# Two-layer transformer trunk with dense and mixture-of-experts feed-forward layers

A Trainium2 kernel in Tile, and a series of changes to it. Each change is traced through the code, then its result is given.

The kernel keeps 256 tokens of width 1024 in `h` and runs a forgetting-attention layer with a dense feed-forward part, then a stick-breaking attention layer with a routed mixture of eight experts. Weights arrive by DMA into `raw` tiles; `split` makes a rounded part `whi` on the ScalarE and the remainder `wlo` on the VectorE, and `mm3` sums three TensorE products in PSUM. Experts run in pairs: `one_hot` builds a selection matrix, `gather` collects tokens with matmuls, and `combine` adds the gated result to `h`; an `If` block repeats the work for experts with more than 128 tokens. Every tile belongs to a tag with a fixed number of slots, and the recorded reads and writes of tiles give the waits between engines and the release of slots.

## The inputs

The reference program's inputs, by name, type and shape:

~~~text
x: float32 [1, 256, 1024]
p: float32 [2, 1, 256, 256]
attn_norm: float32 [2, 1024]
ffn_norm: float32 [2, 1024]
w_in_a: float32 [1, 1024, 3088]
b_f: float32 [1, 16]
w_o_a: float32 [1, 1024, 1024]
kv_norm: float32 [1024]
w_kv: float32 [1024, 2048]
w_q_b: float32 [1, 1024, 1024]
w_o_b: float32 [1, 1024, 1024]
w_gu_dense: float32 [1, 1024, 5632]
w_down_dense: float32 [1, 2816, 1024]
router_w: float32 [1, 1024, 8]
router_b: float32 [1, 8]
w_gu_moe: float32 [1, 8, 1024, 7168]
w_down_moe: float32 [1, 8, 3584, 1024]
w_ple_proj: float32 [2, 256, 1024]
w_ple_gate: float32 [2, 1024, 1024]
final_norm: float32 [1024]
~~~

## The kernel

This version passes the check below.

~~~python
import math
from contextlib import ExitStack, nullcontext
import concourse.bass as bass
import concourse.tile as tile
from concourse import bass_utils, mybir
from concourse.masks import make_identity
from concourse._compat import with_exitstack
F32 = mybir.dt.float32
F32R = mybir.dt.float32r
BF16 = mybir.dt.bfloat16
I32 = mybir.dt.int32
AF = mybir.ActivationFunctionType
ALU = mybir.AluOpType
AX = mybir.AxisListType
P = 128
S = 256
NT = S // P
D = 1024
KT = D // P
HD = 64
NH = D // HD
NPAIR = NH // 2
DPLE = 256
F = 2816
FE = 3584
NE = 8
EPS = 1e-6
NEG = -1.0e30
PC = 2048
GA0, GA1, GF0, GF1, GKV = range(5)
NRAW = 10
NSPLIT = 4
SLO = 1
QEND = 3
QPER = 2
WAT = (4, 6, 8, 10, 11, 13, 15, 15)
@with_exitstack
def trunk_kernel(
    ctx: ExitStack,
    tc: tile.TileContext,
    x: bass.AP,
    p: bass.AP,
    attn_norm: bass.AP,
    ffn_norm: bass.AP,
    w_in_a: bass.AP,
    b_f: bass.AP,
    w_o_a: bass.AP,
    kv_norm: bass.AP,
    w_kv: bass.AP,
    w_q_b: bass.AP,
    w_o_b: bass.AP,
    w_gu_dense: bass.AP,
    w_down_dense: bass.AP,
    router_w: bass.AP,
    router_b: bass.AP,
    w_gu_moe: bass.AP,
    w_down_moe: bass.AP,
    w_ple_proj: bass.AP,
    w_ple_gate: bass.AP,
    final_norm: bass.AP,
    out: bass.AP,
    dbg=None,
):
    nc = tc.nc
    pe, act, dve, pool, sp = nc.tensor, nc.scalar, nc.vector, nc.gpsimd, nc.sync
    PSUM = bass.MemoryType.PSUM
    def dump(name, ap):
        if dbg is not None and name in dbg:
            pool.dma_start(out=dbg[name], in_=ap)
    const = ctx.enter_context(tc.tile_pool(name="const", bufs=1))
    small = ctx.enter_context(tc.tile_pool(name="small", bufs=4))
    wpool = ctx.enter_context(tc.tile_pool(name="wpool", bufs=NSPLIT))
    tpool = ctx.enter_context(tc.tile_pool(name="tpool", bufs=2))
    def rows(w):
        return w.rearrange("(n p) c -> p n c", p=P)
    h = const.tile([P, NT, D], F32, name="h")
    grow = const.tile([P, P], F32, name="grow")
    pool.memset(grow, 0.0)
    sp.dma_start(out=h[:, 0, :], in_=x[0, 0:P, :])
    sp.dma_start(out=grow[0:2 * KT, :], in_=attn_norm.rearrange("l (k p) -> (l k) p", p=P))
    sp.dma_start(out=h[:, 1, :], in_=x[0, P:S, :])
    fraw = wpool.tile([P, KT, NH], F32, name="raw", bufs=NRAW)
    act.dma_start(out=fraw, in_=rows(w_in_a[0])[:, :, 3 * D:3 * D + NH])
    bf_col = const.tile([NH, 1], F32, name="bf_col")
    act.dma_start(out=bf_col, in_=b_f[0].rearrange("(h o) -> h o", o=1))
    act.preload_act_table_set("natural_log_exp_and_others")
    ident = const.tile([P, P], F32, name="ident")
    make_identity(nc, ident)
    identr = const.tile([NH, NH], F32R, name="identr")
    dve.tensor_copy(out=identr, in_=ident[0:NH, 0:NH])
    identb = const.tile([P, P], BF16, name="identb")
    dve.tensor_copy(out=identb, in_=ident)
    def masked(where, name, keep, mult_p, step, body, fill, dt=F32):
        m = where.tile([P, P], dt, name=name)
        pool.memset(m, body)
        pool.affine_select(out=m, in_=m, pattern=[[step, P]], compare_op=keep, fill=fill, base=0,
                           channel_multiplier=mult_p)
        return m
    before = masked(const, "before", ALU.is_gt, -1, 1, 1.0, 0.0, BF16)
    onesb = const.tile([P, P], BF16, name="onesb")
    pool.memset(onesb, 1.0)
    mhalf = const.tile([P, 1], F32, name="mhalf")
    pool.memset(mhalf, -0.5)
    gT = const.tile([P, 5, KT], F32, name="gT")
    ring = {"more": None, "at": 0}
    def load(*srcs):
        n = srcs[0].shape[1]
        ring["at"] = (ring["at"] + 1) % (NRAW + 1)
        if ring["more"] is not None and ring["at"] == 0:
            raw = ring["more"].tile([P, PC], F32, name="more")
        else:
            raw = wpool.tile([P, PC], F32, name="raw", bufs=NRAW)
        rv = raw.rearrange("p (n c) -> p n c", n=n)
        c0 = 0
        for s in srcs:
            sp.dma_start(out=rv[:, :, c0:c0 + s.shape[2]], in_=s)
            c0 += s.shape[2]
        return raw, n
    def split(piece):
        raw, n = piece
        half = PC // 2
        got = []
        for j in range(2):
            src = raw[:, j * half:(j + 1) * half]
            hi = wpool.tile([P, half], F32R, name="whi")
            lo = wpool.tile([P, half], F32R, name="wlo")
            ring["split"] = act.activation(out=hi, in_=src, func=AF.Copy).ins
            dve.tensor_tensor(out=lo, in0=src, in1=hi.bitcast(F32), op=ALU.subtract)
            got += [(hi[:, i * PC // n:(i + 1) * PC // n], lo[:, i * PC // n:(i + 1) * PC // n]) for i in range(n // 2)]
        return got
    def piece(*srcs):
        return split(load(*srcs))
    def mm3(ps, ahi, alo, bhi, blo, start, stop):
        pe.matmul(ps, lhsT=ahi, rhs=bhi, start=start, stop=False)
        pe.matmul(ps, lhsT=ahi, rhs=blo, start=False, stop=False)
        pe.matmul(ps, lhsT=alo, rhs=bhi, start=False, stop=stop)
    def inv_rms(ms):
        rs = small.tile([P, 1], F32, name="rs")
        pool.tensor_scalar(rs, ms, EPS, None, op0=ALU.add)
        pool.tensor_tensor(out=rs, in0=rs, in1=mhalf, op=ALU.pow)
        return rs
    def rstd(src, sq, late=False):
        ms = small.tile([P, 1], F32, name="ms")
        ins = act.activation(out=sq, in_=src, func=AF.Square, scale=1.0 / math.sqrt(D), accum_out=ms)
        if late:
            tc.keep_in_program_order(ins)
        return inv_rms(ms)
    def rstd_row(rs, bank):
        rp = bank()
        for tt in range(NT):
            pe.transpose(out=rp[:, tt * P:(tt + 1) * P], in_=rs[tt].broadcast_to([P, P]), identity=ident)
        row = tpool.tile([P, S], F32, name="row", bufs=1)
        act.activation(out=row, in_=rp[:, 0:S], func=AF.Copy)
        return row
    def aT_tile():
        return tpool.tile([P, KT, S], F32R, name="aThi"), tpool.tile([P, KT, S], F32R, name="aTlo")
    def transposed(src, bank):
        pts = []
        for k2 in range(KT // 2):
            pt = bank().rearrange("p (a b) -> p a b", a=2)
            pts.append(pt)
            for kk in range(2):
                k = 2 * k2 + kk
                for tt in range(NT):
                    pe.transpose(out=pt[:, kk, tt * P:(tt + 1) * P], in_=src[:, tt, k * P:(k + 1) * P], identity=ident)
        return pts
    def gained(pts, g):
        hi, lo = aT_tile()
        for k2, pt in enumerate(pts):
            if g is None:
                ks = slice(2 * k2, 2 * k2 + 2)
                act.activation(out=hi[:, ks, :], in_=pt, func=AF.Copy)
                dve.tensor_tensor(out=lo[:, ks, :], in0=pt, in1=hi[:, ks, :].bitcast(F32), op=ALU.subtract)
                continue
            for k in (2 * k2, 2 * k2 + 1):
                act.activation(out=hi[:, k, :], in_=pt[:, k % 2, :], func=AF.Copy, scale=gT[:, g, k:k + 1])
            for k in (2 * k2, 2 * k2 + 1):
                dve.scalar_tensor_tensor(out=lo[:, k, :], in0=pt[:, k % 2, :], scalar=gT[:, g, k:k + 1],
                                         in1=hi[:, k, :].bitcast(F32), op0=ALU.mult, op1=ALU.subtract)
        return hi, lo
    def cols(w, c0, q):
        return rows(w)[:, 4 * q:4 * q + 4, c0:c0 + 512]
    def gemm_T(aT, pieces, bank, apart=False):
        ahi, alo = aT
        ps = [bank() for _ in range(NT)]
        for q in range(2):
            w = pieces(q)
            order = [(kk, tt) for kk in range(4) for tt in range(NT)]
            if apart and q == 1:
                order.sort(key=lambda t: t[1])
            for kk, tt in order:
                k = 4 * q + kk
                t = slice(tt * P, (tt + 1) * P)
                mm3(ps[tt], ahi[:, k, t], alo[:, k, t], *w[kk], k == 0, k == KT - 1)
        return ps
    def gemm_W_steps(aT, w, c0, bank, ps):
        ahi, alo = aT
        ps += [bank().rearrange("p (a b) -> p a b", a=2) for _ in range(2)]
        for q in range(2):
            wp = piece(cols(w, c0, q))
            for kk in range(4):
                k = 4 * q + kk
                whi, wlo = wp[kk]
                for f in range(4):
                    fs = slice(f * P, (f + 1) * P)
                    mm3(ps[f // 2][:, f % 2, :], whi[:, fs], wlo[:, fs], ahi[:, k, :], alo[:, k, :],
                        k == 0 and f % 2 == 0, k == KT - 1 and f % 2 == 1)
                yield
    def gemm_W(aT, w, c0, bank):
        ps = []
        for _ in gemm_W_steps(aT, w, c0, bank, ps):
            pass
        return ps
    def accumulate(ps, wp, a, first, last):
        order = [(j, hf) for j in range(len(a)) for hf in range(2)]
        if last:
            order.sort(key=lambda t: t[1])
        for j, hf in order:
            c = slice(hf * 512, (hf + 1) * 512)
            for tt in range(NT):
                t = slice(tt * P, (tt + 1) * P)
                mm3(ps[tt][hf], a[j][0][:, t], a[j][1][:, t], wp[j][0][:, c], wp[j][1][:, c],
                    first and j == 0, last and j == len(a) - 1)
    def add_residual(ps, rs=None):
        for hf in range(2):
            for tt in range(NT):
                c = slice(hf * 512, (hf + 1) * 512)
                if rs is None:
                    dve.tensor_tensor(out=h[:, tt, c], in0=ps[tt][hf], in1=h[:, tt, c], op=ALU.add)
                else:
                    dve.scalar_tensor_tensor(out=h[:, tt, c], in0=ps[tt][hf], scalar=rs[tt], in1=h[:, tt, c],
                                             op0=ALU.mult, op1=ALU.add)
    def ple_load(i):
        pin = wpool.tile([P, NT, DPLE], F32, name="raw", bufs=NRAW)
        sp.dma_start(out=pin, in_=p[i, 0].rearrange("(n q) d -> q n d", q=P))
        return pin
    def ple_turn(pin, bank):
        both = wpool.tile([P, 2, 2, S], F32R, name="raw", bufs=NRAW)
        phi, plo = both[:, 0], both[:, 1]
        pt = bank().rearrange("p (a b) -> p a b", a=2)
        for k in range(2):
            for tt in range(NT):
                pe.transpose(out=pt[:, k, tt * P:(tt + 1) * P], in_=pin[:, tt, k * P:(k + 1) * P], identity=ident)
        act.activation(out=phi, in_=pt, func=AF.Copy)
        dve.tensor_tensor(out=plo, in0=pt, in1=phi.bitcast(F32), op=ALU.subtract)
        return phi, plo
    def ple_product(i, parts, pp, bank):
        phi, plo = parts
        w = piece(rows(w_ple_proj[i]))
        for hf in range(2):
            c = slice(hf * 512, (hf + 1) * 512)
            for tt in range(NT):
                t = slice(tt * P, (tt + 1) * P)
                ps = bank()
                for k in range(2):
                    mm3(ps, phi[:, k, t], plo[:, k, t], w[k][0][:, c], w[k][1][:, c], k == 0, k == 1)
                act.activation(out=pp[:, tt, c], in_=ps, func=AF.Copy)
            yield
    def ple_add(hf, tt, ps, pp, sg, dst):
        c = slice(hf * 512, (hf + 1) * 512)
        act.activation(out=sg, in_=ps, func=AF.Sigmoid)
        dve.tensor_tensor(out=sg, in0=sg, in1=pp[:, tt, c], op=ALU.mult)
        dve.tensor_tensor(out=dst[:, tt, c], in0=h[:, tt, c], in1=sg, op=ALU.add)
    def blocks(ps):
        return ps.rearrange("p (a b) -> p a b", b=256)[:, :, 0:P]
    def mask2(m):
        return m.rearrange("p (o c) -> p o c", o=1).broadcast_to([P, 2, P])
    def along(row, n):
        return row.rearrange("p (o t) -> p o t", o=1).broadcast_to([row.shape[0], n, S])
    def evac_k(dst, f0, ps, row):
        for b in range(2):
            dve.tensor_tensor(out=dst[:, f0 + 2 * b:f0 + 2 * b + 2, :], in0=ps[b], in1=along(row, 2), op=ALU.mult)
    def evac_q(dst, f0, ps, row):
        for b in range(2):
            for hh in range(2):
                r = slice(hh * HD, (hh + 1) * HD)
                dve.scalar_tensor_tensor(out=dst[r, f0 + 2 * b:f0 + 2 * b + 2, hh, :], in0=ps[b][r], in1=along(row[r], 2),
                                         scalar=1.0 / math.sqrt(HD), op0=ALU.mult, op1=ALU.mult)
    def evac_v(dst, hf, ps, rs):
        for tt in range(NT):
            act.activation(out=dst[:, tt, hf * 512:(hf + 1) * 512], in_=ps[tt], func=AF.Copy, scale=rs[tt])
    def qkv_tiles(pool_):
        qT = pool_.tile([P, KT, 2, S], F32, name="qT")
        for hh in range(2):
            pool.memset(qT[(1 - hh) * HD:(2 - hh) * HD, :, hh, :], 0.0)
        return qT, pool_.tile([P, KT, S], F32, name="kT"), pool_.tile([P, NT, D], F32, name="v")
    def attend_out(v, hp, pT, ot_ps, hh):
        o = ot_ps[hh * HD:(hh + 1) * HD, :]
        c = slice((2 * hp + hh) * HD, (2 * hp + hh + 1) * HD)
        pe.matmul(o[:, 0:S], lhsT=v[:, 0, c], rhs=pT[:, 0:S], start=True, stop=False)
        pe.matmul(o[:, P:S], lhsT=v[:, 1, c], rhs=pT[:, S:S + P], start=False, stop=True)
    def finish_pair(oT, hp, ot_ps):
        act.activation(out=oT[0][:, hp, :], in_=ot_ps, func=AF.Copy)
        dve.tensor_tensor(out=oT[1][:, hp, :], in0=ot_ps, in1=oT[0][:, hp, :].bitcast(F32), op=ALU.subtract)
    def attend_wo(pair, oT, w_o, bank, last):
        ps = [[bank() for _ in range(2)] for _ in range(NT)]
        def product(k):
            accumulate(ps, piece(rows(w_o)[:, k:k + 2, :]), [(oT[0][:, j, :], oT[1][:, j, :]) for j in (k, k + 1)],
                       k == 0, k == KT - 2)
        pair(4)
        pair(5)
        product(0)
        pair(6)
        product(2)
        pair(7)
        last()
        product(4)
        product(6)
        add_residual(ps)
    keep, moe = ExitStack(), ExitStack()
    lay = ExitStack()
    mm = lay.enter_context(tc.tile_pool(name="mm", bufs=4, space=PSUM))
    mbank = lambda: mm.tile([P, 512], F32, name="mm")
    gp = mbank()
    pe.transpose(out=gp[:, 0:P], in_=grow, identity=ident)
    dve.tensor_copy(out=gT[:, 0:2, :].rearrange("p a b -> p (a b)"), in_=gp[:, 0:2 * KT])
    act.dma_start(out=grow[2 * KT:4 * KT, :], in_=ffn_norm.rearrange("l (k p) -> (l k) p", p=P))
    act.dma_start(out=grow[4 * KT:5 * KT, :], in_=kv_norm.rearrange("(k p) -> k p", p=P))
    aT = gained(transposed(h, mbank), GA0)
    fox = ExitStack()
    hpool = fox.enter_context(tc.tile_pool(name="hpool", bufs=1))
    work = fox.enter_context(tc.tile_pool(name="work", bufs=2))
    qT, kT, v = qkv_tiles(hpool)
    rs = [rstd(h[:, tt, :], v[:, tt, :]) for tt in range(NT)]
    row = rstd_row(rs, mbank)
    fox_mask = masked(hpool, "fox_mask", ALU.is_ge, 1, -1, 0.0, NEG, BF16)
    wi = w_in_a[0]
    def forget_gates():
        fhi = work.tile([P, KT, NH], F32R, name="pr")
        flo = work.tile([P, KT, NH], F32R, name="pr")
        act.activation(out=fhi, in_=fraw, func=AF.Copy)
        dve.tensor_tensor(out=flo, in0=fraw, in1=fhi.bitcast(F32), op=ALU.subtract)
        fps = mbank()
        for k in range(KT):
            mm3(fps[0:NH, 0:S], fhi[:, k, :], flo[:, k, :], aT[0][:, k, :], aT[1][:, k, :], k == 0, k == KT - 1)
        tmp = hpool.tile([P, NH // 2, S], F32, name="bc")
        fy = tmp[0:NH, 0, :]
        dve.tensor_tensor(out=fy, in0=fps[0:NH, 0:S], in1=row[0:NH, :], op=ALU.mult)
        dve.tensor_scalar(fy, fy, bf_col, -1.0, op0=ALU.add, op1=ALU.mult)
        fa = tmp[0:NH, 1, :]
        dve.scalar_tensor_tensor(out=fa, in0=fy, scalar=-1.0, in1=fy, op0=ALU.mult, op1=ALU.max)
        act.activation(out=fa, in_=fa, func=AF.Exp, scale=-1.0)
        act.activation(out=fa, in_=fa, func=AF.Ln, bias=1.0)
        nlog = [tmp[0:NH, 2, :], tmp[0:NH, 3, :]]
        dve.scalar_tensor_tensor(out=nlog[0], in0=fy, scalar=0.0, in1=fa, op0=ALU.max, op1=ALU.add)
        cur = 0
        d = 1
        while d < S:
            a, b = nlog[cur], nlog[1 - cur]
            dve.tensor_copy(out=b[:, 0:d], in_=a[:, 0:d])
            dve.tensor_tensor(out=b[:, d:S], in0=a[:, d:S], in1=a[:, 0:S - d], op=ALU.add)
            cur = 1 - cur
            d *= 2
        dump("nlc", nlog[cur])
        chi = hpool.tile([NH, S], F32R, name="chi")
        clo = hpool.tile([NH, S], F32R, name="clo")
        act.activation(out=chi, in_=nlog[cur], func=AF.Copy)
        dve.tensor_tensor(out=clo, in0=nlog[cur], in1=chi.bitcast(F32), op=ALU.subtract)
        return chi, clo
    def on_all(half):
        bc = hpool.tile([P, NH // 2, S], F32, name="bc")
        for i in range(4):
            cp = mbank()
            for hh in range(2):
                hd = 8 * half + 2 * i + hh
                pick = identr[:, hd:hd + 1].broadcast_to([NH, P])
                for j in range(2):
                    pe.matmul(cp[:, hh * S:(hh + 1) * S], lhsT=pick, rhs=cparts[j], start=hh == 0 and j == 0,
                              stop=hh == 1 and j == 1)
            act.activation(out=bc[:, 2 * i:2 * i + 2, :].rearrange("p a b -> p (a b)"), in_=cp, func=AF.Copy)
        return bc
    def fox_pair(hp, att, bc):
        ot_ps = att.tile([P, S], F32, name="ot", bufs=1)
        mx = small.tile([P, 2, 2], F32, name="mx")
        nm = small.tile([P, 2, 2], F32, name="nm")
        ls = small.tile([P, 2, 2], F32, name="ls")
        rl = small.tile([P, 2, 2], F32, name="rl")
        pr = work.tile([P, 2, 3 * P], F32, name="pr")
        cuts = ((0, P), (P, 3 * P))
        for hh in range(2):
            z = att.tile([P, 512], F32, name="z")
            pe.matmul(z[:, 0:P], lhsT=qT[:, hp, hh, 0:P], rhs=kT[:, hp, 0:P], start=True, stop=False)
            pe.matmul(z[:, P:3 * P], lhsT=qT[:, hp, hh, P:S], rhs=kT[:, hp, :], start=False, stop=False)
            pe.matmul(blocks(z), lhsT=identb, rhs=mask2(fox_mask), start=False, stop=True)
            for tt, (a, b) in enumerate(cuts):
                dve.tensor_tensor_reduce(out=pr[:, hh, a:b], in0=z[:, a:b], in1=bc[:, (2 * hp + hh) % 8, 0:b - a], scale=1.0,
                                         scalar=-3.0e38, op0=ALU.add, op1=ALU.max, accum_out=mx[:, hh, tt:tt + 1])
        dve.tensor_scalar(nm, mx, -1.0, None, op0=ALU.mult)
        for hh in range(2):
            for tt, (a, b) in enumerate(cuts):
                act.activation(out=pr[:, hh, a:b], in_=pr[:, hh, a:b], func=AF.Exp, bias=nm[:, hh, tt:tt + 1],
                               accum_out=ls[:, hh, tt:tt + 1])
        dve.reciprocal(out=rl, in_=ls)
        for hh in range(2):
            for tt, (a, b) in enumerate(cuts):
                dve.tensor_scalar(pr[:, hh, a:b], pr[:, hh, a:b], rl[:, hh, tt:tt + 1], None, op0=ALU.mult)
            tp = att.tile([P, 512], F32, name="tp", bufs=1)
            for j in range(3):
                pe.transpose(out=tp[:, j * P:(j + 1) * P], in_=pr[:, hh, j * P:(j + 1) * P], identity=ident)
            pT = work.tile([P, 3 * P], F32, name="pT")
            act.activation(out=pT, in_=tp[:, 0:3 * P], func=AF.Copy)
            attend_out(v, hp, pT, ot_ps, hh)
        finish_pair(oT, hp, ot_ps)
    with tc.tile_pool(name="att", bufs=2, space=PSUM) as att:
        cparts = forget_gates()
        for half in range(2):
            c0 = half * 512
            evac_q(qT, 4 * half, gemm_W(aT, wi, c0, mbank), row)
            evac_k(kT, 4 * half, gemm_W(aT, wi, D + c0, mbank), row)
            evac_v(v, half, gemm_T(aT, lambda q: piece(cols(wi, 2 * D + c0, q)), mbank), rs)
            bc = on_all(half)
            if half == 0:
                oT = aT_tile()
                for hp in range(4):
                    fox_pair(hp, att, bc)
                p_in = ple_load(0)
        gp = mbank()
        pe.transpose(out=gp[:, 0:P], in_=grow, identity=ident)
        dve.tensor_copy(out=gT[:, 2:5, :].rearrange("p a b -> p (a b)"), in_=gp[:, 2 * KT:5 * KT])
        p_T = ple_turn(p_in, mbank)
        attend_wo(lambda hp: fox_pair(hp, att, bc), oT, w_o_a[0], mbank, lambda: None)
    dump("kT", kT)
    dump("v", v)
    dump("h1", h)
    fox.close()
    with tc.tile_pool(name="gu", bufs=4, space=PSUM) as gu, tc.tile_pool(name="work", bufs=2) as work:
        gbank = lambda: gu.tile([P, 512], F32, name="gu")
        pp = work.tile([P, NT, D], F32, name="pp", bufs=1)
        ple = ple_product(0, p_T, pp, mbank)
        next(ple)
        pts = transposed(h, gbank)
        list(ple)
        aT = gained(pts, GF0)
        wg, wd = rows(w_gu_dense[0]), rows(w_down_dense[0])
        ps = [[mbank() for _ in range(2)] for _ in range(NT)]
        nch = F // (2 * P)
        def hidden0(c):
            f0 = c * 2 * P
            gps = [gbank().rearrange("p (a b) -> p a b", a=2) for _ in range(2)]
            for q in range(2):
                w = piece(wg[:, 4 * q:4 * q + 4, f0:f0 + 2 * P], wg[:, 4 * q:4 * q + 4, F + f0:F + f0 + 2 * P])
                for kk in range(4):
                    k = 4 * q + kk
                    whi, wlo = w[kk]
                    for f in range(2):
                        for i in range(2):
                            fs = slice((2 * i + f) * P, (2 * i + f + 1) * P)
                            mm3(gps[f][:, i, :], whi[:, fs], wlo[:, fs], aT[0][:, k, :], aT[1][:, k, :],
                                k == 0 and i == 0, k == KT - 1 and i == 1)
            if c == 0:
                rs.extend(rstd(h[:, tt, :], sq[:, tt, :]) for tt in range(NT))
                row.append(rstd_row(rs, gbank))
            hhi = work.tile([P, 2, S], F32R, name="hhi")
            hlo = work.tile([P, 2, S], F32R, name="hlo")
            for f in range(2):
                sg = work.tile([P, S], F32, name="sgm")
                dve.tensor_tensor(out=sg, in0=gps[f][:, 0, :], in1=row[0], op=ALU.mult)
                act.activation(out=sg, in_=sg, func=AF.Silu)
                hm = work.tile([P, S], F32, name="hm")
                dve.tensor_tensor(out=hm, in0=gps[f][:, 1, :], in1=sg, op=ALU.mult)
                act.activation(out=hhi[:, f, :], in_=hm, func=AF.Copy)
                dve.tensor_tensor(out=hlo[:, f, :], in0=hm, in1=hhi[:, f, :].bitcast(F32), op=ALU.subtract)
            return [(hhi[:, f, :], hlo[:, f, :]) for f in range(2)]
        rs, row = [], []
        sq = work.tile([P, NT, D], F32, name="sq", bufs=1)
        late = None
        for c in range(nch + 1):
            hid = hidden0(c) if c < nch else None
            if late is not None:
                accumulate(ps, piece(wd[:, 2 * c - 2:2 * c, :]), late, c == 1, c == nch)
            late = hid
        add_residual(ps, rs)
        dump("h2", h)
        hT = gained(transposed(h, gbank), None)
        for hf in range(2):
            ps = gemm_T(hT, lambda q: piece(cols(w_ple_gate[0], hf * 512, q)), gbank)
            for tt in range(NT):
                ple_add(hf, tt, ps[tt], pp, work.tile([P, 512], F32, name="psg"), h)
        dump("h3", h)
        pts = transposed(h, gbank)
        kvT = gained(pts, GKV)
        k_ps = gemm_W(kvT, w_kv, 0, mbank)
        aT = gained(pts, GA1)
    tc.keep_in_program_order(act.preload_act_table_set("natural_log_exp_and_others"))
    sb = ExitStack()
    hpool = sb.enter_context(tc.tile_pool(name="hpool", bufs=1))
    work = sb.enter_context(tc.tile_pool(name="work", bufs=4))
    qT, kT, v = qkv_tiles(hpool)
    stick_mask = masked(hpool, "stick_mask", ALU.is_gt, -1, 1, 0.0, NEG, BF16)
    ntri = hpool.tile([P, P], F32R, name="ntri")
    nones = hpool.tile([P, P], F32, name="nones")
    dve.tensor_copy(out=ntri, in_=masked(work, "ab", ALU.is_ge, 1, -1, -1.0, 0.0))
    pool.memset(nones, -1.0)
    def stick_scores(hd, att):
        hp, hh = hd // 2, hd % 2
        z = att.tile([P, 512], F32, name="z")
        ab = work.tile([P, 3 * P], F32, name="ab")
        pe.matmul(z[:, 0:S], lhsT=kT[:, hp, 0:P], rhs=qT[:, hp, hh, :], start=True, stop=False)
        pe.matmul(z[:, S:S + P], lhsT=kT[:, hp, P:S], rhs=qT[:, hp, hh, P:S], start=False, stop=False)
        pe.matmul(blocks(z), lhsT=identb, rhs=mask2(stick_mask), start=False, stop=True)
        act.activation(out=ab, in_=z[:, 0:3 * P], func=AF.Abs)
        act.activation(out=ab, in_=ab, func=AF.Exp, scale=-1.0)
        act.activation(out=ab, in_=ab, func=AF.Ln, bias=1.0)
        dve.scalar_tensor_tensor(out=ab, in0=z[:, 0:3 * P], scalar=0.0, in1=ab, op0=ALU.max, op1=ALU.add)
        shi = work.tile([P, 3 * P], F32R, name="shi", bufs=2)
        slo = work.tile([P, 3 * P], F32R, name="slo", bufs=SLO)
        act.activation(out=shi, in_=ab, func=AF.Copy)
        dve.tensor_tensor(out=slo, in0=ab, in1=shi.bitcast(F32), op=ALU.subtract)
        return z, ab, (shi, slo)
    def stick_sums(z, ab, parts):
        for part in parts:
            pe.matmul(z[:, 0:3 * P], lhsT=ntri, rhs=part, start=False, stop=False, skip_group_check=True)
        pe.matmul(z[:, P:S], lhsT=nones, rhs=ab[:, S:S + P], start=False, stop=True, skip_group_check=True)
        act.activation(out=ab, in_=z[:, 0:3 * P], func=AF.Exp)
    def stick(att, fill):
        st = {}
        for t in range(-2, NH):
            if t + 2 < NH:
                st[t + 2] = stick_scores(t + 2, att)
            if 0 <= t + 1 < NH:
                stick_sums(*st[t + 1])
            if t >= 0:
                hp, hh = t // 2, t % 2
                if hh == 0:
                    ot_ps = att.tile([P, S], F32, name="ot", bufs=1)
                attend_out(v, hp, st.pop(t)[1], ot_ps, hh)
                if hh:
                    finish_pair(oT, hp, ot_ps)
            fill(t)
    def open_moe():
        sb.close()
        opened.extend(s.enter_context(tc.tile_pool(name=n, bufs=b))
                      for s, n, b in ((keep, "route", 1), (moe, "ys", 1), (moe, "epool", 2)))
    opened = []
    with tc.tile_pool(name="att", bufs=3, space=PSUM) as att:
        for half in range(2):
            ps = k_ps if half == 0 else gemm_W(kvT, w_kv, half * 512, mbank)
            if half == 0:
                rs = [rstd(h[:, tt, :], v[:, tt, :]) for tt in range(NT)]
                row = rstd_row(rs, mbank)
            evac_k(kT, 4 * half, ps, row)
        for half in range(2):
            evac_v(v, half, gemm_T(kvT, lambda q: piece(cols(w_kv, D + half * 512, q)), mbank), rs)
        oT = aT_tile()
        p_in = ple_load(1)
        evac_q(qT, 0, gemm_W(aT, w_q_b[0], 0, mbank), row)
        q_ps, wo_ps, wo_w, p_T = [], [], {}, []
        q_steps = gemm_W_steps(aT, w_q_b[0], 512, mbank, q_ps)
        def product(k):
            if k == 0:
                wo_ps.extend([mbank() for _ in range(2)] for _ in range(NT))
            if k % 2 == 0:
                wo_w.update(zip((k, k + 1), piece(rows(w_o_b[0])[:, k:k + 2, :])))
            accumulate(wo_ps, [wo_w.pop(k)], [(oT[0][:, k, :], oT[1][:, k, :])], k == 0, k == KT - 1)
        def fill(t):
            if t < QEND:
                for _ in range(QPER):
                    next(q_steps, None)
            elif t == QEND:
                for _ in q_steps:
                    pass
                evac_q(qT, 4, q_ps, row)
                p_T.append(ple_turn(p_in, mbank))
            for k, at in enumerate(WAT):
                if at == t:
                    if k == 6:
                        open_moe()
                    product(k)
        stick(att, fill)
        add_residual(wo_ps)
    dump("h4", h)
    route, ys, epool = opened
    yhi = ys.tile([P, NT, D], F32R, name="yhi")
    ylo = ys.tile([P, NT, D], F32R, name="ylo")
    pp = route.tile([P, NT, D], F32, name="pp")
    iota1 = route.tile([P, P], F32, name="iota1")
    pool.iota(iota1, pattern=[[1, P]], base=1, channel_multiplier=0, allow_small_or_imprecise_dtypes=True)
    pos1 = route.tile([P, NT, NE], F32, name="pos1")
    gate = route.tile([P, NT, NE], F32, name="gate")
    cnt = route.tile([1, NE], I32, name="cnt")
    cmax = route.tile([1, 1], I32, name="cmax")
    with tc.tile_pool(name="rt", bufs=1) as rt, tc.tile_pool(name="rps", bufs=4, space=PSUM) as rps:
        rbank = lambda: rps.tile([P, 512], F32, name="rps")
        rraw = rt.tile([P, KT, NE], F32, name="rraw")
        act.dma_start(out=rraw, in_=rows(router_w[0]))
        rb = rt.tile([NE, 1], F32, name="rb")
        act.dma_start(out=rb, in_=router_b[0].rearrange("(e o) -> e o", o=1))
        rhi = rt.tile([P, KT, NE], F32R, name="rhi")
        rlo = rt.tile([P, KT, NE], F32R, name="rlo")
        act.activation(out=rhi, in_=rraw, func=AF.Copy)
        dve.tensor_tensor(out=rlo, in0=rraw, in1=rhi.bitcast(F32), op=ALU.subtract)
        iota8 = rt.tile([P, NT, NE], F32, name="iota8")
        pool.iota(iota8, pattern=[[0, NT], [1, NE]], base=0, channel_multiplier=0, allow_small_or_imprecise_dtypes=True)
        fT = gained(transposed(h, rbank), GF1)
        rs = [rstd(h[:, tt, :], ylo[:, tt, :], True) for tt in range(NT)]
        list(ple_product(1, p_T[0], pp, mbank))
        with tc.high_priority():
            lps = rbank()
            for k in range(KT):
                mm3(lps[0:NE, 0:S], rhi[:, k, :], rlo[:, k, :], fT[0][:, k, :], fT[1][:, k, :], k == 0, k == KT - 1)
            row = rstd_row(rs, rbank)
            lT = rt.tile([NE, S], F32, name="lT")
            dve.tensor_tensor(out=lT, in0=lps[0:NE, 0:S], in1=row[0:NE, :], op=ALU.mult)
            dve.tensor_scalar(lT, lT, rb, None, op0=ALU.add)
            lt = rbank()
            for tt in range(NT):
                pe.transpose(out=lt[:, tt * NE:(tt + 1) * NE], in_=lT[:, tt * P:(tt + 1) * P], identity=ident[0:NE, 0:NE])
            lg = rt.tile([P, NT, NE], F32, name="lg")
            dve.tensor_copy(out=lg.rearrange("p a b -> p (a b)"), in_=lt[:, 0:NT * NE])
            top = rt.tile([P, NT, 8], F32, name="top")
            ix = rt.tile([P, NT, 8], mybir.dt.uint32, name="ix")
            for tt in range(NT):
                dve.max(out=top[:, tt, :], in_=lg[:, tt, :])
                dve.max_index(out=ix[:, tt, :], in_max=top[:, tt, :], in_values=lg[:, tt, :])
            ixf = rt.tile([P, NT, 8], F32, name="ixf")
            dve.tensor_copy(out=ixf, in_=ix)
            hot = rt.tile([P, 2, NT, NE], F32, name="hot")
            for j in range(2):
                dve.tensor_tensor(out=hot[:, j], in0=iota8, in1=ixf[:, :, j:j + 1].broadcast_to([P, NT, NE]), op=ALU.is_equal)
            sel = rt.tile([P, NT, NE], BF16, name="sel")
            dve.tensor_tensor(out=sel, in0=hot[:, 0], in1=hot[:, 1], op=ALU.add)
            pps = rbank()[:, 0:3 * NE].rearrange("p (a b) -> p a b", b=NE)
            pe.matmul(pps[:, 0, :], lhsT=before, rhs=sel[:, 0, :], start=True, stop=False)
            pe.matmul(pps[:, 1:3, :], lhsT=onesb, rhs=sel[:, 0:1, :].broadcast_to([P, 2, NE]), start=False, stop=False)
            pe.matmul(pps[:, 1, :], lhsT=before, rhs=sel[:, 1, :], start=False, stop=False)
            pe.matmul(pps[:, 2, :], lhsT=onesb, rhs=sel[:, 1, :], start=False, stop=True)
            dve.scalar_tensor_tensor(out=pos1, in0=pps[:, 0:2, :], scalar=1.0, in1=sel, op0=ALU.add, op1=ALU.mult)
            cm = rt.tile([1, 1], F32, name="cm")
            dve.tensor_reduce(out=cm, in_=pps[0:1, 2, :], axis=AX.X, op=ALU.max)
            dve.tensor_copy(out=cnt, in_=pps[0:1, 2, :])
            dve.tensor_copy(out=cmax, in_=cm)
        for tt in range(NT):
            for hf in range(2):
                c = slice(hf * 512, (hf + 1) * 512)
                act.activation(out=yhi[:, tt, c], in_=h[:, tt, c], func=AF.Copy, scale=rs[tt])
                dve.scalar_tensor_tensor(out=ylo[:, tt, c], in0=h[:, tt, c], scalar=rs[tt], in1=yhi[:, tt, c].bitcast(F32),
                                         op0=ALU.mult, op1=ALU.subtract)
        gt = rt.tile([P, 2, NT], F32, name="gt")
        dve.tensor_tensor(out=gt[:, 1, :], in0=top[:, :, 1], in1=top[:, :, 0], op=ALU.subtract)
        act.activation(out=gt[:, 1, :], in_=gt[:, 1, :], func=AF.Exp)
        dve.tensor_scalar(gt[:, 0, :], gt[:, 1, :], 1.0, None, op0=ALU.add)
        dve.reciprocal(out=gt[:, 0, :], in_=gt[:, 0, :])
        dve.tensor_tensor(out=gt[:, 1, :], in0=gt[:, 1, :], in1=gt[:, 0, :], op=ALU.mult)
        g2 = rt.tile([P, NT, NE], F32, name="g2")
        for j, dst in ((0, gate), (1, g2)):
            g = gt[:, j, :].rearrange("p (t o) -> p t o", o=1).broadcast_to([P, NT, NE])
            dve.tensor_tensor(out=dst, in0=hot[:, j], in1=g, op=ALU.mult)
        dve.tensor_tensor(out=gate, in0=gate, in1=g2, op=ALU.add)
        dump("gate", gate)
        dump("posm", pos1)
    lay.close()
    NC = FE // 512
    def one_hot(es, base):
        m = epool.tile([P, NT, 2 * P], F32R, name="hot", bufs=1)
        for j, e in enumerate(es):
            for tt in range(NT):
                q = pos1[:, tt, e:e + 1]
                if base:
                    q = small.tile([P, 1], F32, name="pq")
                    dve.tensor_scalar(q, pos1[:, tt, e:e + 1], -float(base), None, op0=ALU.add)
                ins = dve.tensor_scalar(m[:, tt, j * P:(j + 1) * P], iota1, q, None, op0=ALU.is_equal)
        return m, ins.ins
    def gather(m, n, bank):
        hi, lo = aT_tile()
        for k in range(KT):
            xp = bank()
            ks = slice(k * P, (k + 1) * P)
            for tt in range(NT):
                pe.matmul(xp[:, 0:n], lhsT=yhi[:, tt, ks], rhs=m[:, tt, 0:n], start=tt == 0, stop=False)
                pe.matmul(xp[:, 0:n], lhsT=ylo[:, tt, ks], rhs=m[:, tt, 0:n], start=False, stop=tt == NT - 1)
            act.activation(out=hi[:, k, 0:n], in_=xp[:, 0:n], func=AF.Copy, scale=gT[:, GF1, k:k + 1])
            dve.scalar_tensor_tensor(out=lo[:, k, 0:n], in0=xp[:, 0:n], scalar=gT[:, GF1, k:k + 1],
                                     in1=hi[:, k, 0:n].bitcast(F32), op0=ALU.mult, op1=ALU.subtract)
        return hi, lo
    def to_tokens(m, j, bank):
        mt = epool.tile([P, S], F32R, name="hotT", bufs=1)
        tp = bank()
        for tt in range(NT):
            pe.transpose(out=tp[:, tt * P:(tt + 1) * P], in_=m[:, tt, j * P:(j + 1) * P].bitcast(F32), identity=ident)
        act.activation(out=mt, in_=tp[:, 0:S], func=AF.Copy)
        return mt
    def half_step(wg, c, xT, s0, psum):
        ps = psum.tile([P, 512], F32, name="gu")
        for q in range(2):
            w = piece(cols(wg, c, q))
            for kk in range(4):
                k = 4 * q + kk
                mm3(ps, xT[0][:, k, s0:s0 + P], xT[1][:, k, s0:s0 + P], *w[kk], k == 0, k == KT - 1)
        return ps
    def hidden(g, u):
        sg = epool.tile([P, 512], F32, name="sg")
        act.activation(out=sg, in_=g, func=AF.Silu)
        dve.tensor_tensor(out=sg, in0=u, in1=sg, op=ALU.mult)
        return sg
    def hidden_T(sg, bank):
        tp = bank()
        for j in range(4):
            pe.transpose(out=tp[:, j * P:(j + 1) * P], in_=sg[:, j * P:(j + 1) * P], identity=ident)
        hhi = epool.tile([P, 512], F32R, name="hhi", bufs=3)
        hlo = epool.tile([P, 512], F32R, name="hlo", bufs=3)
        act.activation(out=hhi, in_=tp, func=AF.Copy)
        dve.tensor_tensor(out=hlo, in0=tp, in1=hhi.bitcast(F32), op=ALU.subtract)
        return hhi, hlo
    def down_step(wd, c, hT, y):
        for q in range(2):
            w = piece(rows(wd)[:, 4 * c + 2 * q:4 * c + 2 * q + 2, :])
            order = [(kk, hf) for kk in range(2) for hf in range(2)]
            if c == NC - 1 and q == 1:
                order.sort(key=lambda t: t[1])
            for kk, hf in order:
                j = 2 * q + kk
                js = slice(j * P, (j + 1) * P)
                cs = slice(hf * 512, (hf + 1) * 512)
                mm3(y[hf], hT[0][:, js], hT[1][:, js], w[kk][0][:, cs], w[kk][1][:, cs],
                    c == 0 and j == 0, c == NC - 1 and j == 3)
    def parts(y):
        yp = []
        for hf in range(2):
            yh = epool.tile([P, 512], F32R, name="hhi", bufs=3)
            yl = epool.tile([P, 512], F32R, name="hlo", bufs=3)
            act.activation(out=yh, in_=y[hf], func=AF.Copy)
            dve.tensor_tensor(out=yl, in0=y[hf], in1=yh.bitcast(F32), op=ALU.subtract)
            yp.append((yh, yl))
        return yp
    def combine(e, yp, mt, bank):
        for hf in range(2):
            c = slice(hf * 512, (hf + 1) * 512)
            for tt in range(NT):
                t = slice(tt * P, (tt + 1) * P)
                o = bank()
                pe.matmul(o, lhsT=mt[:, t], rhs=yp[hf][0], start=True, stop=False)
                pe.matmul(o, lhsT=mt[:, t], rhs=yp[hf][1], start=False, stop=True)
                dve.scalar_tensor_tensor(out=h[:, tt, c], in0=o, scalar=gate[:, tt, e:e + 1], in1=h[:, tt, c],
                                         op0=ALU.mult, op1=ALU.add)
    def run_experts(groups, base):
        todo = [(gi, j, c) for gi, es in enumerate(groups) for j in range(len(es)) for c in range(NC)]
        gathered, late, y, mt = {}, [], None, None
        banks = ExitStack()
        psum = banks.enter_context(tc.tile_pool(name="eps", bufs=2, space=PSUM))
        tps = banks.enter_context(tc.tile_pool(name="tps", bufs=4, space=PSUM))
        bank = lambda: tps.tile([P, 512], F32, name="tp")
        def prepare(gi):
            m, last = one_hot(groups[gi], base)
            gathered[gi] = (m, gather(m, len(groups[gi]) * P, bank))
            return last
        def finish(step, hT):
            nonlocal y, mt
            gi, j, c = step
            e = groups[gi][j]
            if c == 1:
                mt = to_tokens(gathered[gi][0], j, bank)
            if c == 0:
                y = [psum.tile([P, 512], F32, name=f"y{hf}", bufs=1) for hf in range(2)]
            down_step(w_down_moe[0, e], c, hT, y)
            if c == NC - 1:
                late.append((e, parts(y), mt))
        first = prepare(0)
        prev = None
        for step in todo:
            gi, j, c = step
            e = groups[gi][j]
            xT = gathered[gi][1]
            with tc.issue_after(first) if prev is None else nullcontext():
                g = half_step(w_gu_moe[0, e], c * 512, xT, j * P, psum)
            if prev is not None:
                hT = hidden_T(prev[1], bank)
            u = half_step(w_gu_moe[0, e], FE + c * 512, xT, j * P, psum)
            sg = hidden(g, u)
            while late:
                combine(*late.pop(0), bank)
            if prev is not None:
                finish(prev[0], hT)
            prev = (step, sg)
            if j == len(groups[gi]) - 1 and c == NC - 3 and gi + 1 < len(groups):
                prepare(gi + 1)
        finish(prev[0], hidden_T(prev[1], bank))
        combine(*late.pop(0), bank)
        banks.close()
    ring.update(more=moe.enter_context(tc.tile_pool(name="more", bufs=1)), at=0)
    run_experts([(e, e + 1) for e in range(0, NE, 2)], 0)
    ring.update(more=None)
    dump("h5", h)
    def finish_layer():
        fgain, h6, sgs, ys = [wpool.tile([P, PC], F32, name="raw", bufs=NRAW) for _ in range(4)]
        h6, sgs, ys = [t.rearrange("p (n c) -> p n c", c=c) for t, c in ((h6, D), (sgs, 512), (ys, 512))]
        fgain = fgain[:, 0:D]
        act.dma_start(out=fgain, in_=final_norm.rearrange("(o d) -> o d", o=1).broadcast_to([P, D]))
        with tc.tile_pool(name="end", bufs=4, space=PSUM) as end:
            ebank = lambda: end.tile([P, 512], F32, name="end")
            hT = gained(transposed(h, ebank), None)
            ahead = {}
            gate = lambda hf, q: piece(cols(w_ple_gate[1], hf * 512, q))
            ms = [[small.tile([P, 1], F32, name=f"fm{tt}{hf}", bufs=1) for hf in range(2)] for tt in range(NT)]
            for hf in range(2):
                c = slice(hf * 512, (hf + 1) * 512)
                ps = gemm_T(hT, lambda q: ahead.pop((hf, q), None) or gate(hf, q), ebank, hf == 1)
                if hf == 0:
                    ahead[1, 0] = gate(1, 0)
                for tt in range(NT):
                    sg = sgs[:, 2 * hf + tt]
                    with tc.issue_after(ring["split"]):
                        ple_add(hf, tt, ps[tt], pp, sg, h6)
                    act.activation(out=sg, in_=h6[:, tt, c], func=AF.Square, scale=1.0 / math.sqrt(D),
                                   accum_out=ms[tt][hf])
                    if hf == 0:
                        continue
                    dve.tensor_tensor(out=ms[tt][0], in0=ms[tt][0], in1=ms[tt][1], op=ALU.add)
                    rs = inv_rms(ms[tt][0])
                    for i in range(2):
                        c = slice(i * 512, (i + 1) * 512)
                        dve.scalar_tensor_tensor(out=ys[:, 2 * tt + i], in0=h6[:, tt, c], scalar=rs, in1=fgain[:, c],
                                                 op0=ALU.mult, op1=ALU.mult)
                        (sp if i else act).dma_start(out=out[0, tt * P:(tt + 1) * P, c], in_=ys[:, 2 * tt + i])
    finish_layer()
    most = nc.values_load(cmax[0:1, 0:1], min_val=0, max_val=S)
    with tc.If(most > P):
        for e in range(NE):
            count = nc.values_load(cnt[0:1, e:e + 1], min_val=0, max_val=S)
            with tc.If(count > P):
                run_experts([(e,)], P)
        finish_layer()
    moe.close()
    keep.close()
_INS = ['x', 'p', 'attn_norm', 'ffn_norm', 'w_in_a', 'b_f', 'w_o_a', 'kv_norm', 'w_kv', 'w_q_b', 'w_o_b', 'w_gu_dense',
        'w_down_dense', 'router_w', 'router_b', 'w_gu_moe', 'w_down_moe', 'w_ple_proj', 'w_ple_gate', 'final_norm']
_OUTS = [((1, 256, 1024), 'float32')]
def kernel(**inputs):
    import numpy as _np
    import concourse.bacc as _bacc
    import concourse.tile as _tile
    from concourse import mybir as _mybir
    from concourse.bass_utils import run_bass_kernel_spmd as _run
    nc = _bacc.Bacc("TRN2", target_bir_lowering=False, num_devices=1)
    arrays, args = {}, []
    for name in _INS:
        a = _np.ascontiguousarray(inputs[name])
        arrays[f"in_{name}_dram"] = a
        args.append(nc.dram_tensor(f"in_{name}_dram", a.shape, _mybir.dt.from_np(a.dtype), kind="ExternalInput").ap())
    for i, (shape, dtype) in enumerate(_OUTS):
        dt = _mybir.dt.from_np(_np.dtype(dtype))
        args.append(nc.dram_tensor(f"out_{i}_dram", shape, dt, kind="ExternalOutput").ap())
    with _tile.TileContext(nc) as tc:
        trunk_kernel(tc, *args)
    r = _run(nc, [arrays], core_ids=[0])
    got = tuple(r.results[0][f"out_{i}_dram"] for i in range(len(_OUTS)))
    return got[0]
~~~

## The check

Each version is built for the chip and then run in the instruction-level simulator with its race detector on. The run must end, and the outputs must be finite and agree with the reference within bounds. A version can fail by a data race (a PSUM bank conflict among them), a semaphore race, a deadlock, NaN or inf, wrong values, a read of memory that it has not written, or a refusal by the build. The simulator fills memory that was never written with NaN and refuses most reads of bytes that still belong to an earlier tile. Tile gives a tile its slot at its first write; tiles of one tag take their slots in the order in which the code first writes them, while other ready work may be reordered; a deadlock over slots is found when the kernel is built.

## Change 1, to the kernel above

~~~diff
--- before.py
+++ after.py
@@ -754,14 +754,13 @@
             down_step(w_down_moe[0, e], c, hT, y)
             if c == NC - 1:
                 late.append((e, parts(y), mt))
-        first = prepare(0)
+        prepare(0)
         prev = None
         for step in todo:
             gi, j, c = step
             e = groups[gi][j]
             xT = gathered[gi][1]
-            with tc.issue_after(first) if prev is None else nullcontext():
-                g = half_step(w_gu_moe[0, e], c * 512, xT, j * P, psum)
+            g = half_step(w_gu_moe[0, e], c * 512, xT, j * P, psum)
             if prev is not None:
                 hT = hidden_T(prev[1], bank)
             u = half_step(w_gu_moe[0, e], FE + c * 512, xT, j * P, psum)
~~~

The change drops the `issue_after(first)` block around the first `half_step` of `run_experts`, so its VectorE instructions are no longer queued behind the last `one_hot` write. Two things are to be checked: whether the tile dependencies alone order `half_step`'s matmuls after the writes of `whi`, `wlo` and `xT` they read, and whether `whi` and `wlo` slots can always be freed when those splits precede `one_hot`.

`issue_after` adds an issue-order edge without a semaphore, and only for instructions on the engine of `first`, the VectorE. In `half_step` that covers the `wlo` subtractions of `split`. The matmuls run on TensorE. They read `whi` from the ScalarE, `wlo` from the VectorE, and `xT`, which `gather` writes with `act.activation` and `dve.scalar_tensor_tensor`. Each is a recorded write and read of one tile, so every matmul still waits for its writers.

One piece makes two `whi` and two `wlo` tiles, so the first `half_step` takes all `NSPLIT = 4` slots of each tag. The earlier holders are read by matmuls traced before it. These four free after the matmuls of `half_step`, which need `gather`, which needs `m`.

`one_hot` reads `pos1` and `iota1` and writes tag `hot`; `gather` takes `aThi`, `aTlo` and `tp` slots. Neither takes a `whi` or `wlo` slot, and a fifth `wlo` gets its slot only after those matmuls release one, so no circle forms.

Verdict: it passes the check.

Result: the version passed the check.

## Change 2, on top of change 1

~~~diff
--- before.py
+++ after.py
@@ -1,5 +1,5 @@
 import math
-from contextlib import ExitStack, nullcontext
+from contextlib import ExitStack
 import concourse.bass as bass
 import concourse.tile as tile
 from concourse import bass_utils, mybir
@@ -33,7 +33,7 @@
 SLO = 1
 QEND = 3
 QPER = 2
-WAT = (4, 6, 8, 10, 11, 13, 15, 15)
+WAT = (4,6,8,9,11,13,15,15)
 @with_exitstack
 def trunk_kernel(
     ctx: ExitStack,
@@ -234,9 +234,8 @@
         pin = wpool.tile([P, NT, DPLE], F32, name="raw", bufs=NRAW)
         sp.dma_start(out=pin, in_=p[i, 0].rearrange("(n q) d -> q n d", q=P))
         return pin
-    def ple_turn(pin, bank):
-        both = wpool.tile([P, 2, 2, S], F32R, name="raw", bufs=NRAW)
-        phi, plo = both[:, 0], both[:, 1]
+    def ple_turn(pin, phi, plo, bank):
+        phi, plo = [t.rearrange("p (a b) -> p a b", a=2) for t in (phi, plo)]
         pt = bank().rearrange("p (a b) -> p a b", a=2)
         for k in range(2):
             for tt in range(NT):
@@ -292,21 +291,6 @@
     def finish_pair(oT, hp, ot_ps):
         act.activation(out=oT[0][:, hp, :], in_=ot_ps, func=AF.Copy)
         dve.tensor_tensor(out=oT[1][:, hp, :], in0=ot_ps, in1=oT[0][:, hp, :].bitcast(F32), op=ALU.subtract)
-    def attend_wo(pair, oT, w_o, bank, last):
-        ps = [[bank() for _ in range(2)] for _ in range(NT)]
-        def product(k):
-            accumulate(ps, piece(rows(w_o)[:, k:k + 2, :]), [(oT[0][:, j, :], oT[1][:, j, :]) for j in (k, k + 1)],
-                       k == 0, k == KT - 2)
-        pair(4)
-        pair(5)
-        product(0)
-        pair(6)
-        product(2)
-        pair(7)
-        last()
-        product(4)
-        product(6)
-        add_residual(ps)
     keep, moe = ExitStack(), ExitStack()
     lay = ExitStack()
     mm = lay.enter_context(tc.tile_pool(name="mm", bufs=4, space=PSUM))
@@ -369,8 +353,7 @@
                               stop=hh == 1 and j == 1)
             act.activation(out=bc[:, 2 * i:2 * i + 2, :].rearrange("p a b -> p (a b)"), in_=cp, func=AF.Copy)
         return bc
-    def fox_pair(hp, att, bc):
-        ot_ps = att.tile([P, S], F32, name="ot", bufs=1)
+    def fox_weights(hp, att, bc):
         mx = small.tile([P, 2, 2], F32, name="mx")
         nm = small.tile([P, 2, 2], F32, name="nm")
         ls = small.tile([P, 2, 2], F32, name="ls")
@@ -394,6 +377,10 @@
         for hh in range(2):
             for tt, (a, b) in enumerate(cuts):
                 dve.tensor_scalar(pr[:, hh, a:b], pr[:, hh, a:b], rl[:, hh, tt:tt + 1], None, op0=ALU.mult)
+        return pr
+    def fox_out(hp, att, pr):
+        ot_ps = att.tile([P, S], F32, name="ot", bufs=1)
+        for hh in range(2):
             tp = att.tile([P, 512], F32, name="tp", bufs=1)
             for j in range(3):
                 pe.transpose(out=tp[:, j * P:(j + 1) * P], in_=pr[:, hh, j * P:(j + 1) * P], identity=ident)
@@ -403,22 +390,43 @@
         finish_pair(oT, hp, ot_ps)
     with tc.tile_pool(name="att", bufs=2, space=PSUM) as att:
         cparts = forget_gates()
-        for half in range(2):
+        oT = aT_tile()
+        w = {}
+        def qkv(half):
             c0 = half * 512
             evac_q(qT, 4 * half, gemm_W(aT, wi, c0, mbank), row)
+            if half:
+                fox_out(3, att, w.pop(3))
             evac_k(kT, 4 * half, gemm_W(aT, wi, D + c0, mbank), row)
+            bc = on_all(half)
+            w[4 * half] = fox_weights(4 * half, att, bc)
             evac_v(v, half, gemm_T(aT, lambda q: piece(cols(wi, 2 * D + c0, q)), mbank), rs)
-            bc = on_all(half)
-            if half == 0:
-                oT = aT_tile()
-                for hp in range(4):
-                    fox_pair(hp, att, bc)
-                p_in = ple_load(0)
+            return bc
+        def step(hp):
+            w[hp] = fox_weights(hp, att, bc)
+            fox_out(hp - 1, att, w.pop(hp - 1))
+        bc = qkv(0)
+        for hp in range(1, 4):
+            step(hp)
+        bc = qkv(1)
         gp = mbank()
         pe.transpose(out=gp[:, 0:P], in_=grow, identity=ident)
         dve.tensor_copy(out=gT[:, 2:5, :].rearrange("p a b -> p (a b)"), in_=gp[:, 2 * KT:5 * KT])
-        p_T = ple_turn(p_in, mbank)
-        attend_wo(lambda hp: fox_pair(hp, att, bc), oT, w_o_a[0], mbank, lambda: None)
+        both = wpool.tile([P, 2, 512], F32R, name="raw", bufs=NRAW)
+        p_T = ple_turn(ple_load(0), both[:, 0], both[:, 1], mbank)
+        ps = [[mbank() for _ in range(2)] for _ in range(NT)]
+        def product(k):
+            accumulate(ps, piece(rows(w_o_a[0])[:, k:k + 2, :]), [(oT[0][:, j, :], oT[1][:, j, :]) for j in (k, k + 1)],
+                       k == 0, k == KT - 2)
+        step(5)
+        product(0)
+        step(6)
+        product(2)
+        step(7)
+        product(4)
+        fox_out(7, att, w.pop(7))
+        product(6)
+        add_residual(ps)
     dump("kT", kT)
     dump("v", v)
     dump("h1", h)
@@ -542,9 +550,8 @@
         for half in range(2):
             evac_v(v, half, gemm_T(kvT, lambda q: piece(cols(w_kv, D + half * 512, q)), mbank), rs)
         oT = aT_tile()
-        p_in = ple_load(1)
         evac_q(qT, 0, gemm_W(aT, w_q_b[0], 0, mbank), row)
-        q_ps, wo_ps, wo_w, p_T = [], [], {}, []
+        q_ps, wo_ps, wo_w = [], [], {}
         q_steps = gemm_W_steps(aT, w_q_b[0], 512, mbank, q_ps)
         def product(k):
             if k == 0:
@@ -560,13 +567,15 @@
                 for _ in q_steps:
                     pass
                 evac_q(qT, 4, q_ps, row)
-                p_T.append(ple_turn(p_in, mbank))
             for k, at in enumerate(WAT):
                 if at == t:
                     if k == 6:
                         open_moe()
                     product(k)
+        p_in = ple_load(1)
         stick(att, fill)
+        p_T = ple_turn(p_in, *[opened[2].tile([P, 512], F32R, name=n, bufs=3) for n in ("hhi", "hlo")],
+                       lambda: att.tile([P, 512], F32, name="z"))
         add_residual(wo_ps)
     dump("h4", h)
     route, ys, epool = opened
@@ -593,7 +602,7 @@
         pool.iota(iota8, pattern=[[0, NT], [1, NE]], base=0, channel_multiplier=0, allow_small_or_imprecise_dtypes=True)
         fT = gained(transposed(h, rbank), GF1)
         rs = [rstd(h[:, tt, :], ylo[:, tt, :], True) for tt in range(NT)]
-        list(ple_product(1, p_T[0], pp, mbank))
+        list(ple_product(1, p_T, pp, mbank))
         with tc.high_priority():
             lps = rbank()
             for k in range(KT):
~~~

The change splits `fox_pair` into `fox_weights` and `fox_out` run one pair apart, moves one `WAT` entry, and turns the second `p` slice after `stick` into `hhi` and `hlo` tiles. Two things are to be checked: whether each `pr` tile held in `w` keeps its slot until its `fox_out` reads it, and whether the `hhi`, `hlo` and `z` tiles given to `ple_turn` take memory whose earlier accesses are finished.

`work` has `bufs=2`, and tag `pr` serves `fhi` and `flo` first, then one tile per pair. `step(hp)` writes the tile of `hp` in `fox_weights`, then `fox_out` transposes that of `hp - 1`, so two are live. The next `fox_weights` needs the slot of `hp - 1`, whose last readers, the `pe.transpose` lines, already stand before it. At the seam, `fox_out(3, att, w.pop(3))` precedes the weights of pair 4. Two slots suffice.

`open_moe` runs in `fill(15)`, after the last `attend_out` and `finish_pair`, so every access to the `sb` pools precedes `sb.close()`, and the first writes of `hhi` and `hlo` wait for them. `wo_ps` holds all four `mm` banks, but `z` has three slots, and the `Exp` of `stick_sums` last reads the final head's `z` at t = 14. Four transposes fill its 512 columns.

The moved `WAT` entry runs `product(3)` at t = 9; pair 3 is finished at t = 7.

Verdict: it passes the check.

Result: the version passed the check.

## Change 3, on top of change 2

~~~diff
--- before.py
+++ after.py
@@ -572,10 +572,7 @@
                     if k == 6:
                         open_moe()
                     product(k)
-        p_in = ple_load(1)
         stick(att, fill)
-        p_T = ple_turn(p_in, *[opened[2].tile([P, 512], F32R, name=n, bufs=3) for n in ("hhi", "hlo")],
-                       lambda: att.tile([P, 512], F32, name="z"))
         add_residual(wo_ps)
     dump("h4", h)
     route, ys, epool = opened
@@ -602,7 +599,7 @@
         pool.iota(iota8, pattern=[[0, NT], [1, NE]], base=0, channel_multiplier=0, allow_small_or_imprecise_dtypes=True)
         fT = gained(transposed(h, rbank), GF1)
         rs = [rstd(h[:, tt, :], ylo[:, tt, :], True) for tt in range(NT)]
-        list(ple_product(1, p_T, pp, mbank))
+        list(ple_product(1, p_T[0], pp, mbank))
         with tc.high_priority():
             lps = rbank()
             for k in range(KT):
@@ -667,8 +664,8 @@
                 if base:
                     q = small.tile([P, 1], F32, name="pq")
                     dve.tensor_scalar(q, pos1[:, tt, e:e + 1], -float(base), None, op0=ALU.add)
-                ins = dve.tensor_scalar(m[:, tt, j * P:(j + 1) * P], iota1, q, None, op0=ALU.is_equal)
-        return m, ins.ins
+                dve.tensor_scalar(m[:, tt, j * P:(j + 1) * P], iota1, q, None, op0=ALU.is_equal)
+        return m
     def gather(m, n, bank):
         hi, lo = aT_tile()
         for k in range(KT):
@@ -749,9 +746,8 @@
         tps = banks.enter_context(tc.tile_pool(name="tps", bufs=4, space=PSUM))
         bank = lambda: tps.tile([P, 512], F32, name="tp")
         def prepare(gi):
-            m, last = one_hot(groups[gi], base)
+            m = one_hot(groups[gi], base)
             gathered[gi] = (m, gather(m, len(groups[gi]) * P, bank))
-            return last
         def finish(step, hT):
             nonlocal y, mt
             gi, j, c = step
~~~

The change removes `ple_load(1)` and the `ple_turn` after `stick`, passes `p_T[0]` to `ple_product(1, ...)`, and makes `one_hot` return only `m`. Two things are to be checked: whether every caller of `one_hot` and `prepare` needs nothing but `m` and `gathered`, and whether `p_T[0]` at that call is a `phi`, `plo` pair made from `p[1]`.

`prepare` calls `m = one_hot(groups[gi], base)`, which takes one value, and stores `m` with the result of `gather` in `gathered[gi]`. `run_experts` reads `gathered[gi][1]` as `xT` and hands `gathered[gi][0]` to `to_tokens`. `prepare(0)` and `prepare(gi + 1)` are bare statements. The first place holds.

With the lines around `stick` gone, `p_T` is still bound by the first layer: `p_T = ple_turn(ple_load(0), both[:, 0], both[:, 1], mbank)`. That is the tuple `(phi, plo)`, so `p_T[0]` is `phi` alone, a view of 128 x 2 x 256. `ple_product` begins with `phi, plo = parts`. Unpacking the view walks its leading dimension, 128 partitions, and two names cannot take 128 entries. `list(...)` starts the generator during tracing, so the build stops there, before `run_experts` is traced.

The diff holds a second fault: `phi` carries `p[0]`, and `p[1]` is no longer loaded. The unpacking is met first because it happens before any instruction runs.

Verdict: the build refuses it.

Result: the version was refused by the build.

~~~text
ValueError: too many values to unpack (expected 2)
  line 847, in kernel: trunk_kernel(tc, *args)
  line 602, in trunk_kernel: list(ple_product(1, p_T[0], pp, mbank))
  line 247, in ple_product: phi, plo = parts
~~~
